# A change to a kernel

A Trainium2 kernel in raw Bass. Each change is traced through the code before it is run; then its result is given, and at the end why.

## The inputs

From the reference program:

~~~python
D_MODEL = 1024
BATCH = 1
SEQ = 512
DEPTH = 1
N_META = 16
D_MIX = 2 * D_MODEL
D_SSD = D_MIX // 2
SSD_HEAD_DIM = 64
SSD_HEADS = D_SSD // SSD_HEAD_DIM
SSD_GROUPS = 2
SSD_HEADS_PER_GROUP = SSD_HEADS // SSD_GROUPS
SSD_STATE = 128
SSD_CONV = 4
SSD_CHUNK = 256
D_XBC = D_SSD + 2 * SSD_GROUPS * SSD_STATE
D_S5 = D_MIX - D_SSD
S5_GROUP_WIDTH = 16
S5_GROUPS = D_S5 // S5_GROUP_WIDTH
S5_STATE = 64
D_FF = 4 * D_MODEL
D_IN_PROJ = D_SSD + D_XBC + SSD_HEADS + D_S5
NORM_EPS = 1e-5
DT_MIN = 0.001
DT_MAX = 0.1
_first_inputs = first_inputs
_narrow_inputs = first_inputs
DEPTH_2 = 2
CTX_LEN = 256
GRID_W = 64
CONV_DIM = 512
CONV_K = 31
NA_HEADS = 8
HEAD_DIM = 64
NA_DIM = NA_HEADS * HEAD_DIM
NA_KH_MAX = 8
NA_KW = 16
ROPE_THETA = 10000.0
FFN_DIM = 2816
FFN_CONV_K = 3
N_BRANCH = 2
EPS = 1e-6
GLU_END = 2 * CONV_DIM
QKV_END = GLU_END + 3 * NA_DIM
IN_DIM = QKV_END + N_BRANCH * D_MODEL
_drawn_inputs = setup_inputs
def setup_inputs(seed=0):
    out = dict(first_inputs(seed))
    for name, value in second_inputs(seed + 1).items():
        if name != "x":
            out[name + "_2"] = value
    return out
def setup_inputs(seed=0):
    import zlib
    import numpy as np
    out = dict(_drawn_inputs(seed))
    spreads = {}
    factors = {'lam_re': 6.675,
     'ctx_2': 2.748,
     'norm1_g_2': 8.0,
     'conv_dw_b_2': 8.0,
     'conv_ln_g_2': 8.0,
     'conv_ln_b_2': 8.0,
     'na_rpb_2': 8.0,
     'norm2_g_2': 6.392,
     'ffn_dw_b_2': 6.896,
     'final_norm_g_2': 2.837}
    for name, (base, spread) in spreads.items():
        noise = np.random.default_rng([zlib.crc32(name.encode()), seed]).standard_normal(out[name].shape)
        drawn = base * np.exp(spread * noise) if base else spread * noise
        out[name] = jnp.asarray(drawn.astype(out[name].dtype))
    for name, factor in factors.items():
        out[name] = (out[name] * factor).astype(out[name].dtype)
    return out
~~~

## The kernel

This version passes the check below. Parts that the changes do not touch are left out, as marked.

~~~python
import itertools
import math
import numpy as np
import concourse.bass as bass
import concourse.mybir as mybir
from concourse.alu_op_type import AluOpType as ALU
F32 = mybir.dt.float32
F32R = mybir.dt.float32r
ACT = mybir.ActivationFunctionType
AX = mybir.AxisListType
P = 128
DM = 1024
NT = DM // P
# ... lines 14 to 22 left out
LB = 8
NB = TM // LB
NB0 = N_META // LB
NPAIR = S5_G // 2
NBW = NB - 1
# ... lines 28 to 59 left out
    at = 0
# ... lines 61 to 70 left out
CONST = {"ident": 0, "ones": 128, "ones512": 256, "tri": 384, "rot": 512, "cos": 640, "sin": 1152, "keep": 1664}
NCONST = 1664 + NCH * CHUNK
class Steps:
    def __init__(self, sem, names, first=0):
        self.sem, self.names, self.n = sem, names, len(names)
# ... lines 76 to 82 left out
    def past(self, step, i=0, back=0):
        return (i + (self.first + CREDIT - back)) * self.n + self.names.index(step) + 1
def build(nc, A, out, ud, yd, pd):
    base, K = 16640, 1024
    def at(name, shape, offset, dt=F32):
        assert base + offset + int(np.prod(shape[1:])) * 4 <= 229368, name
        return nc.alloc_sbuf_tensor_at(name, shape, dt, offset=base + offset, align_bytes=4)
    def sem(name):
        return nc.alloc_semaphore(name)
    def steps(name, *names):
        s = Steps(sem(name), names)
        every_steps.append(s)
        return s
# ... lines 96 to 109 left out
    O_HH = O_X + 2 * XB
    O_HL = O_HH + 16 * K
# ... lines 112 to 118 left out
    O_M = O_V + NVEC * 4
# ... lines 120 to 122 left out
    O_KC = -(-(base + O_M + 832 + 256) // 64) * 64 - base
    kctx = at("kctx", [P, 4, CTX], O_KC)
    vctx = at("vctx", [P, 2, CONV], O_KC + 4 * K)
    SC = O_KC + 8 * K
    ps = nc.alloc_psum_tensor("ps", [P, 8, 512], F32)
    ident = cst[:, CONST["ident"]:CONST["ident"] + P]
# ... lines 129 to 131 left out
    rot = cst[:, CONST["rot"]:CONST["rot"] + P]
# ... lines 133 to 182 left out
    def split_hi(act, g, i=0, rb=0):
# ... lines 184 to 188 left out
        act.activation(whi[:, s], wraw[:, s], ACT.Copy).then_inc(hi_done[s], 1)
# ... lines 190 to 349 left out
    def norm_act(act, n, T, eps, split=True, shift=None, dst=None, sums=6, one=False, between=None):
# ... lines 351 to 353 left out
        if T > 512:
            act.wait_ge(n_row.sem, n_row.past("row", n))
            act.activation(flat(nrs[:, 0:T], T), ps[:, 6:8, 0:HALF], ACT.Copy).then_inc(n_root.sem, 1)
# ... lines 357 to 377 left out
    def raw_hi_act(act, n, kt, src, g, dst):
        act.activation(dst[:, kt, 0:SEQ], src(kt), ACT.Copy, scale=g(kt)).then_inc(n_hi.sem, 1)
# ... lines 380 to 387 left out
    def keep_busy(pe, bank, n):
        for _ in range(n):
            pe.matmul(ps[:, bank, 0:2 * P], ident, cst[:, 0:2 * P], start=True, stop=True)
# ... lines 391 to 406 left out
    def norm_rows_pe(pe, n, T):
        pe.wait_ge(n_rec.sem, n_rec.past("rec", n))
        for j, w in token_tiles(T):
            for lo, hi in [(j * P, j * P + w)] if T <= 512 or j != 2 else [(256, 264), (264, 384)]:
                bank, at0 = (7, 0) if T <= 512 else (6, 0) if lo < HALF else (7, HALF)
                last = pe.matmul(ps[:, bank, lo - at0:hi - at0], nst[0:w, 1, j:j + 1].to_broadcast([w, P]),
                                 ident[0:w, lo - j * P:hi - j * P], start=True, stop=True)
# ... lines 414 to 474 left out
                    lo=lambda pe, kt: pe.wait_ge(n_lo.sem, n_lo.past("lo", lo_before[NORM[name]] + kt)))
    TB = O_KC
# ... lines 477 to 479 left out
    zs = at("zs", [P, NT, SEQ], O_HL)
# ... lines 481 to 489 left out
    uk = at("uk", [P, 2, LB, NB], O_H + 4224)
    s_uw = [sem(f"s5_u_written{b}") for b in range(2)]
    s_conv = steps("conv", "conv")
    s_cz = sem("conv_pads_zero")
    s_dta, s_dtd = steps("dt_scalar", "exp", "ln"), steps("dt_vector", "absneg", "dt")
    s_xbc = steps("xbc_ready", "x")
# ... lines 496 to 503 left out
    def proj_act(act):
        for m in range(NT):
# ... lines 506 to 509 left out
            act.activation(uk[:, m % 2].rearrange("p k (a c) -> p a c k", a=2),
                           ps[:, 2 * s:2 * s + 2, 0:HALF].rearrange("p a (c k) -> p a c k", k=LB), ACT.Copy).then_inc(acc_free[s], 1)
# ... lines 512 to 527 left out
        for m in range(XBC_TILES):
# ... lines 529 to 531 left out
            act.activation(flat(cin[:, m % 2, 3:3 + TM], TM), acc(s, TM), ACT.Copy)
# ... lines 533 to 578 left out
    f_c, f_r = steps("ada_turned", "cols"), steps("ada_scalar", "rows", "ada")
# ... lines 580 to 591 left out
    def ada_rows(act, a):
# ... lines 593 to 595 left out
        for part in range(3):
            h = slice(32 * part + 32, 32 * part + 34)
            ins = act.activation(ar[h], ps[h, ada_bank(a), :], ACT.Copy)
# ... lines 599 to 601 left out
    def ada_cols(act, a):
        act.wait_ge(f_c.sem, f_c.past("cols", a))
        cols = ps[:, turned_bank(a), 0:24].rearrange("p (j a c) -> p a j c", j=4, a=3)
        act.activation(mod[:, :].rearrange("p l m c -> p (l m c)")[:, 24 * a:24 * a + 24].rearrange("p (a j c) -> p a j c", a=3, j=4),
                       cols, ACT.Copy).then_inc(f_r.sem, 1)
    def ada_turn(pe, a):
        pe.wait_ge(f_r.sem, f_r.past("rows", a))
        pe.wait_ge(f_r.sem, f_r.past("ada", a, 1))
        pick = ident[:, 32:].rearrange("p (a b) -> p a b", a=3)[:, :, 0:2]
# ... lines 611 to 614 left out
    def ada_dve(dve):
        dve.wait_ge(f_r.sem, f_r.past("ada", NT - 1))
        for l in range(2):
            b = colr(f"bada{l}", 48).unsqueeze(2).to_broadcast([P, 48, 2])
            dve.tensor_tensor(mod[:, l], mod[:, l], b, ALU.add)
        dve.drain()
        for l in range(2):
            for k, off in ((0, 8), (1, 32)):
                g = colr(f"n{k + 1}{l}", 8).unsqueeze(2).to_broadcast([P, 8, 2])
# ... lines 624 to 628 left out
    XS = O_HC + 16 * K
# ... lines 630 to 636 left out
    assert XS + 26624 == O_HH + K
    wd = at("wd", [P, 2, 16, CHUNK], O_H)
    d_pro, d_scal, d_exps = (steps("ssd_chunk_sums", "pro"), steps("ssd_scalars", "scal"), steps("ssd_decays", "exps"))
    d_xt, d_tb, d_bc, d_y, d_st = (steps("ssd_x_turned", "xt"), steps("ssd_b_turned", "tb"), steps("ssd_rows", "bc"),
                                   steps("ssd_y", "y"), steps("ssd_states", "st"))
    d_min, d_yv, d_xe, d_cb, d_wm, d_sv = (steps("ssd_clamped", "min"), steps("ssd_y_read", "yv"), steps("ssd_x_to_end", "xe"),
                                           steps("ssd_cb_masked", "cb"), steps("ssd_weights", "wm"), steps("ssd_state", "sv"))
    d_eb, d_w, d_bt, d_sd = (steps("ssd_growth", "eb"), steps("ssd_decayed", "w"), steps("ssd_b_kept", "bt"),
                             steps("ssd_state_decayed", "sd"))
    d_ce, d_gp, d_gd, d_sq = (steps("ssd_c_scaled", "ce"), steps("ssd_gated", "g"), steps("ssd_last_gated", "g"),
                              steps("ssd_squares", "sq"))
    d_ph, d_pp = sem("s5_phases_kept"), sem("s5_last_phases_kept")
    def chunk(c):
        return slice(c * CHUNK, (c + 1) * CHUNK)
    def heads_of(q):
        return slice(4 * q, 4 * q + 4)
    def group(g):
        return slice(8 * g, 8 * g + 8)
    def ssd_prologue_pe(pe):
        all_freed(pe, U_OUT1)
        pe.wait_ge(s_dtd.sem, s_dtd.past("dt"))
        for c in range(NCH):
            for k in range(2):
                pe.transpose(ps[:, 3, 64 + 32 * c + 16 * k:80 + 32 * c + 16 * k], ad[:, k, chunk(c)], ident[0:16, 0:16])
            end = (c + 1) * CHUNK - 1
            last = pe.matmul(ps[:, 3, 256 + 16 * c:272 + 16 * c], ad[:, 0, end:end + 1].to_broadcast([16, P]), ident[0:16, 0:16], start=True, stop=True)
        last.then_inc(d_pro.sem, 1)
    def ssd_turn_pe(pe, c):
        pe.wait_ge(s_xbc.sem, s_xbc.past("x", XBC_TILES - 1))
        pe.wait_ge(d_sv.sem, d_sv.past("sv", c, 1))
        for m in range(8):
            last = pe.transpose(ps[:, m // 4, (m % 4) * P:(m % 4 + 1) * P], xbc[:, m, chunk(c)], ident)
# ... lines 669 to 671 left out
        for g in range(2):
            if c < NCH - 1:
                last = pe.transpose(ps[:, 2, g * P:(g + 1) * P], xbc[:, 8 + g, chunk(c)], ident)
# ... lines 675 to 677 left out
    def ssd_rows_pe(pe, c, q):
# ... lines 679 to 681 left out
        for h in range(4):
            last = pe.matmul(ps[:, 4 + q % 2, h * P:(h + 1) * P], ident[0:16, 4 * q + h:4 * q + h + 1].to_broadcast([16, P]), ad[:, 0, chunk(c)],
# ... lines 684 to 752 left out
    def ssd_keep_act(act, c):
# ... lines 754 to 756 left out
        act.activation(btok[:, :], ps[:, 2, 0:256].rearrange("p (a b) -> p a b", a=2), ACT.Copy).then_inc(d_bt.sem, 1)
    def ssd_state_act(act, c):
        act.wait_ge(d_sv.sem, d_sv.past("sv", c - 1))
        act.wait_ge(d_y.sem, d_y.past("y", 2 * (c - 1) - 1))
        for h in range(16):
            last = act.activation(st[:, (c + 1) % 2, h], st[:, c % 2, h], ACT.Copy, scale=dca[:, c, h:h + 1])
# ... lines 763 to 792 left out
    def ssd_pool(pool):
# ... lines 794 to 798 left out
        for c in range(1, NCH):
            for g in range(2):
# ... lines 801 to 803 left out
                pool.tensor_tensor(ce[:, group(g)], eb[:, group(g)], xbc[:, 10 + g, chunk(c)].unsqueeze(1).to_broadcast([P, 8, CHUNK]),
# ... lines 805 to 811 left out
    def ssd_clamp_dve(dve, c, q):
        dve.wait_ge(d_bc.sem, d_bc.past("bc", 4 * (c - 1) + q))
        dve.tensor_tensor(wd[:, c % 2, heads_of(q)], ps[:, 4 + q % 2].rearrange("p (h l) -> p h l", h=4),
                          adt[:, c, 0, heads_of(q)].unsqueeze(2).to_broadcast([P, 4, CHUNK]), ALU.min).then_inc(d_min.sem, 1)
# ... lines 816 to 821 left out
    def ssd_x_dve(dve, c):
        dve.wait_ge(d_xt.sem, d_xt.past("xt", c))
        last = dve.tensor_tensor(xdt[:, :], ps[:, 0:2].rearrange("p a (h d) -> p (a h) d", d=HEAD),
                                 adt[:, c, 1].unsqueeze(2).to_broadcast([P, 16, HEAD]), ALU.mult)
        if c:
            dve.wait_ge(d_tb.sem, d_tb.past("tb", c))
            dve.tensor_tensor(cbm[:, :], ps[:, 2, 256:512].rearrange("p (a b) -> p a b", a=2),
                              tri.unsqueeze(1).to_broadcast([P, 2, CHUNK]), ALU.mult).then_inc(d_cb.sem, 1)
        dve.drain()
        if c < NCH - 1:
            if c == 0:
                dve.wait_ge(d_exps.sem, d_exps.past("exps"))
            last = dve.tensor_tensor(xe[:, :], xdt[:, :], dte[:, c].unsqueeze(2).to_broadcast([P, 16, HEAD]), ALU.mult)
# ... lines 835 to 844 left out
    def ssd_dve(dve):
# ... lines 846 to 854 left out
        for c in range(1, NCH):
# ... lines 856 to 868 left out
            for g in range(2):
                dve.wait_ge(d_w.sem, d_w.past("w", 2 * (c - 1) + g))
                w = wd[:, c % 2, group(g)]
                dve.tensor_tensor(w, w, cbm[:, g].unsqueeze(1).to_broadcast([P, 8, CHUNK]), ALU.mult).then_inc(d_wm.sem, 1)
# ... lines 873 to 927 left out
    e1, e2 = at("e1", [P, 2, LB + 1, NPAIR], O_HH + 13312), at("e2", [P, 2, LB + 1, NPAIR], SC + 47616)
    ej = at("ej", [P, 2, NPAIR, NBW], SC)
# ... lines 930 to 932 left out
    cab = at("cab", [P, 2, 2, 4, 9, 16], Z1 + 12672)
    ba = at("ba", [P, 2, 4, LB, 16], Z1 + 21888)
    bat = at("bat", [P, 2, 4, P], Z1 + 25984)
    mt = at("mt", [P, 2, 8, P], Z1 + 30080)
    t3 = at("t3", [P, 576], Z1 + 38272)
    assert Z1 + 38272 + 2304 <= O_HH
    spv = at("spv", [P, 2, 4, NBW - 1], O_KC)
    dec = at("dec", [P, 2, 2, 4, NBW], O_KC + 2048)
    Z2 = SC + 16640
    t1, t2, t4 = (at(f"t{n}", [P, 576], Z2 + z) for n, z in ((1, 0), (2, 2304), (4, 4608)))
    vv = at("vv", [P, 2, 4, NBW], Z2 + 6912)
    sv = at("sv", [P, 2, 4, NBW], Z2 + 8992)
# ... lines 945 to 952 stand in the diff
    assert Z2 + 32512 + base <= 229368 and Z2 + 28352 == SC + 44992
    def kept_views(k):
        o = 0
        views = []
        for r, n in ((2, 16), (2, 9), (2, 8), (1, 1)):
# ... lines 958 to 962 left out
    bbar, pw, pwr, m8 = kept_views(kept)
    s5bar, s5pw, s5pwr, s5m8 = kept_views(ks)
    s_5b = sem("s5_b_landed")
    s_5in, s_5c, s_kept, s_back = sem("s5_inputs"), sem("s5_c_landed"), sem("s5_tables_kept"), sem("s5_tables_back")
    s_u3 = [sem(f"s5_u_landed{b}") for b in range(3)]
# ... lines 968 to 975 stand in the diff
    s_m0 = sem("s5_zeroed")
    LR, LI, LS, X1, X8, TH, NN, RR, CN, SN, MG, M8, DEN, AM, CR, CI, Q1, Q2 = range(18)
    E8 = 18
    def q(k):
        return pm[:, k]
# ... lines 981 to 1000 left out
    def powers(dve, w):
        for a, n in ((1, 1), (2, 2), (4, 4)):
            ta, tb = (t[:, 0:n * NPAIR].rearrange("p (a b) -> p a b", a=n) for t in tp)
            b = tuple(w[:, r, a].unsqueeze(1).to_broadcast([P, n, NPAIR]) for r in range(2))
# ... lines 1005 to 1024 left out
    def s5_powers_dve(dve):
# ... lines 1026 to 1052 left out
        wide = lambda x: x.unsqueeze(2).to_broadcast([P, NPAIR, 16])
        cmul(dve, bbar[:, 0], bbar[:, 1], (bin5[:, 0], bin5[:, 1]), (wide(q(CR)), wide(q(CI))), ta, tb)
        powers(dve, pw)
        for k in range(LB):
            ins = dve.tensor_copy(pwr[:, :, k], pw[:, :, LB - 1 - k])
# ... lines 1058 to 1062 left out
        dve.tensor_copy(e2[:, :, 1], e1[:, :, LB])
        dve.drain()
        powers(dve, e2)
    def s5_phases(eng, c):
        pr = slice(8 * c, 8 * c + 8)
        ta, tb = (t[:, 0:512].rearrange("p (q a b) -> p q a b", q=8, a=LB) for t in tp)
        f = tuple(e2[:, r, 0:LB, pr].rearrange("p a q -> p q a").unsqueeze(3).to_broadcast([P, 8, LB, LB]) for r in range(2))
        b = tuple(e1[:, r, 0:LB, pr].rearrange("p b q -> p q b").unsqueeze(2).to_broadcast([P, 8, LB, LB]) for r in range(2))
        o = tuple(ej[:, r, pr, 0:LB * LB].rearrange("p q (a b) -> p q a b", a=LB) for r in range(2))
        cmul(eng, o[0], o[1], b, f, ta, tb)
        ins = eng.tensor_copy(ej[:, :, pr, LB * LB], e2[:, :, LB, pr])
        if c == PHASES_DVE - 1:
            ins.then_inc(d_ph, 1)
        elif c == 3:
            ins.then_inc(d_pp, 1)
    def s5_load(sp, i):
        if i >= 3:
            sp.wait_ge(f_y.sem, f_y.past("y", i - 3))
        for k in range(LB):
            sp.dma_start(u3[i % 3][16 * k:16 * k + 16], ud[i].rearrange("(g h) (k c) -> k h g c", g=8, k=LB)[k]).then_inc(s_u3[i % 3], 16)
    def s5_y_back(eng, i):
        eng.wait_ge(s_yw[i % 2], 128 * (i // 2 + 1))
        if i >= 2:
            eng.wait_ge(f_l.sem, f_l.past("lo", i - 2))
        eng.dma_start(yf[:, i % 2], yd[i % 2]).then_inc(s_yr[i], 16)
# ... lines 1088 to 1093 stand in the diff
            xx = tuple(v.unsqueeze(2).to_broadcast([P, 4, n, 16]) for v in x)
            ww = tuple(v.rearrange("p k q -> p q k").unsqueeze(3).to_broadcast([P, 4, n, 16]) for v in w)
            dve.tensor_tensor(ta, xx[0], ww[0], ALU.mult)
            dve.tensor_tensor(tb, xx[1], ww[1], ALU.mult)
            dve.tensor_tensor(tc, xx[0], ww[1], ALU.mult)
            dve.tensor_tensor(td, xx[1], ww[0], ALU.mult)
# ... lines 1100 to 1103 left out
            if neg:
                ins = dve.scalar_tensor_tensor(o[:, 1].rearrange("p q k h -> p (q k h)"), tc.rearrange("p q k h -> p (q k h)"),
                                               -1.0, td.rearrange("p q k h -> p (q k h)"), ALU.mult, ALU.subtract)
            else:
                ins = dve.tensor_tensor(o[:, 1], tc, td, ALU.add)
            dve.drain()
# ... lines 1110 to 1122 stand in the diff
        if i == 2 * PHASES_DVE:
            dve.wait_ge(d_pp, 1)
        n = 8 * NBW
        e = tuple(ej[:, r, pr].unsqueeze(1).to_broadcast([P, 2, 4, NBW]) for r in range(2))
        w = ps[:, 4:6, 0:4 * NBW].rearrange("p r (q c) -> p r q c", q=4)
        ta, tb = (t[:, 0:n].rearrange("p (r q c) -> p r q c", r=2, q=4) for t in (t1, t2))
        dve.tensor_tensor(ta, w, e[0], ALU.mult)
        dve.tensor_tensor(tb, w, e[1], ALU.mult).then_inc(f_v.sem, 1)
# ... lines 1131 to 1134 left out
        dve.tensor_tensor_scan(sv[:, :].rearrange("p r q c -> p (r q c)"), dec[:, i % 2].rearrange("p r q c -> p (r q c)"),
                               vv[:, :].rearrange("p r q c -> p (r q c)"), 0.0, ALU.mult, ALU.add)
        dve.drain()
        ta, tb = (t[:, 0:8 * (NBW - 1)].rearrange("p (r q c) -> p r q c", r=2, q=4) for t in (t1, t2))
        e = tuple(ej[:, r, pr, 1:].unsqueeze(1).to_broadcast([P, 2, 4, NBW - 1]) for r in range(2))
# ... lines 1140 to 1143 left out
        dve.tensor_tensor(spv[:, 1], tb[:, 0], ta[:, 1], ALU.add).then_inc(f_v.sem, 1)
        dve.drain()
    def s5_lo(dve, i):
        dve.wait_ge(f_h.sem, f_h.past("hi", i))
        dve.tensor_tensor(hlo[:, i], yf[:, i % 2], hhi[:, i].bitcast(F32), ALU.subtract).then_inc(f_l.sem, 1)
    def s5_begin_dve(dve):
        dve.memset(dec[:, :, :, :, 0], 0.0)
        dve.memset(mt[:, :], 0.0).then_inc(s_m0, 1)
# ... lines 1152 to 1159 stand in the diff
                s5_lo(dve, i - 2)
        s5_lo(dve, NT - 2)
        s5_lo(dve, NT - 1)
    def s5_bat_pe(pe, i):
        pe.wait_ge(f_tab.sem, f_tab.past("tab", i))
        pe.wait_ge(f_r.sem, f_r.past("ada", max([a for k, a in ADA_END.items() if k <= i - 3], default=2)))
        for r in range(2):
            for p in range(4):
                last = pe.transpose(ps[:, head_bank(i) + r, p * P:(p + 1) * P], ba[:, r, p].rearrange("p k h -> p (k h)"), ident)
# ... lines 1169 to 1180 stand in the diff
        pe.wait_ge(f_v.sem, f_v.past("rot", i, 1))
        pe.wait_ge(s_u3[i % 3], 128 * (i // 3 + 1))
        for p in range(4):
            for r in range(2):
                for g in range(2):
                    last = pe.matmul(ps[64 * g:64 * g + 64, 4 + r, p * NBW:(p + 1) * NBW],
                                     bat[:, r, p, 64 * g:64 * g + 64], u3[i % 3][:, 2 * p + g, 0:NBW], start=True, stop=True)
        last.then_inc(f_w.sem, 1)
    def s5_y_pe(pe, i, between):
        n = NBW - 1
        pe.wait_ge(f_v.sem, f_v.past("sp", i))
        pe.wait_ge(f_g.sem, f_g.past("g", i, 1))
        for p in range(4):
            for r in range(2):
                for half in range(2):
                    for g in range(2):
                        h = slice(64 * g, 64 * g + 64)
                        pe.matmul(ps[64 * half:64 * half + 64, 6 + g, p * n:(p + 1) * n],
                                  cab[h, i % 2, r, p, 1 + 4 * half:5 + 4 * half].rearrange("p k h -> p (k h)"), spv[h, r, p],
                                  start=p == 0 and r == 0, stop=False)
        between()
        pe.wait_ge(f_d[i % 2], 128 * (i // 2 + 1))
        for p in range(4):
            for g in range(2):
                for half in range(2):
                    last = pe.matmul(ps[64 * half:64 * half + 64, 6 + g, p * n:(p + 1) * n],
                                     mt[:, i % 2, 2 * p + g, 64 * half:64 * half + 64], u3[i % 3][:, 2 * p + g, NB0:], start=False, stop=p == 3)
        last.then_inc(f_y.sem, 1)
    def s5_pe(pe):
# ... lines 1210 to 1217 left out
        for i in range(NT):
# ... lines 1219 to 1232 left out
            if i in ADA_END:
                pe.wait_ge(f_a.sem, f_a.past("bat", min(i + 2, NT - 1)))
                if i == NT - 1:
                    keep_busy(pe, 1, 8)
                ada_turn(pe, ADA_END[i])
            more(7, 8)
    def head_bank(i):
# ... lines 1240 to 1261 stand in the diff
    def s5_y_out(eng, i):
        eng.wait_ge(f_g.sem, f_g.past("g", i))
        if i >= 2:
            eng.wait_ge(s_yr[i - 2], 16)
        for k in range(LB):
# ... lines 1267 to 1280 stand in the diff
                for g in range(U_GLU, U_GLU + R - 1):
                    split_hi(act, g)
                ada_cols(act, ADA_END[i])
            act.wait_ge(f_y.sem, f_y.past("y", i))
            if i >= 2:
                act.wait_ge(s_yw[i % 2], 128 * (i // 2))
            act.activation(yk[:, i % 2].rearrange("p (q g) c -> p g q c", g=2),
# ... lines 1288 to 1299 stand in the diff
                ada_cols(act, ADA_END[i])
        s5_hi(act, NT - 1)
    sgl = at("sgl", [P, 2, SEQ], SC + 16 * K)
    s5o = at("s5o", [P, NT, SEQ], SC)
    def glu_hi_pe(pe, kt):
        if kt == 1:
            pe.wait_ge(f_r.sem, f_r.past("ada", NT - 1))
        pe.wait_ge(f_h.sem, f_h.past("hi", kt))
    def glu_act(act):
        act.wait_ge(f_l.sem, f_l.past("lo", NT - 1))
# ... lines 1310 to 1328 left out
    def glu_dve(dve):
        n, src = NORM["s5"], lambda kt: s5o[:, kt]
        for m in range(NT):
# ... lines 1332 to 1335 left out
            ins = dve.scalar_tensor_tensor(s5o[:, m].rearrange("p (c k) -> p k c", k=LB), ps[:, s, :].rearrange("p (k c) -> p k c", k=LB),
                                           col("b_glu", m), sgl[:, m % 2].rearrange("p (k c) -> p k c", k=LB), ALU.add, ALU.mult)
# ... lines 1338 to 1385 left out
    m_v, m_h, m_l = steps("mlp_square", "v"), steps("mlp_hi", "hi"), steps("mlp_lo", "lo")
    rv = at("rv", [P, 2, SEQ], SC + 4 * K)
    def mlp_pe(pe):
        n = NORM["mlp"]
        def chunk(c, b, last=False):
# ... lines 1391 to 1397 left out
                    lo=lambda pe, kt: pe.wait_ge(m_l.sem, m_l.past("lo", c * 8 + (8 * b + kt))))
# ... lines 1399 to 1405 left out
    def mlp_act(act, context):
        act.dma_start(resc[:, :], A["ctxT"]).then_inc(s_c, 16)
        first = NORM["c0a"]
        def chunk(c):
            for m in range(8):
                act.wait_ge(acc_free[(U_FF + m) % R], read_out(U_FF + m, c, 4))
                act.wait_ge(m_l.sem, m_l.past("lo", c * 8 + m, 2))
# ... lines 1413 to 1415 left out
                act.activation(hhi[:, m], rv[:, m % 2], ACT.Copy).then_inc(m_h.sem, 1)
# ... lines 1417 to 1467 left out
    heads = [(at(f"qT{h}", [P, SEQ], SC + 8 * K * h), at(f"kT{h}", [P, 6 * P], SC + 8 * K * h + 2 * K),
              at(f"vT{h}", [P, 6, P], SC + 8 * K * h + 5 * K)) for h in range(4)]
    pex = at("pex", [P, 2, SEQ], O_HH)
    pT = at("pT", [P, 2, SEQ], O_HH + 4 * K)
    raw = at("raw", [P, 2, SEQ], O_HH + 12 * K)
    vraw = at("vraw", [P, SEQ], O_HL + 14 * K)
    biasb = at("biasb", [P, 4, 2, 2 * P], SC + 40 * K + 768)
    ct = at("ct", [P, SEQ], O_C + 4 * CONST["keep"])
    sm = at("sm", [P, 3, 4], SC + 48 * K + 768)
    lst = at("lst", [P, 2, 4], SC + 48 * K + 832)
    ahead = at("ahead", [P, 1], SC + 48 * K + 864)
    ub = at("ub", [P, 4, SEQ + 2 * PADT], SC + 32 * K)
    co = at("co", [P, 4, SEQ], O_HL)
    cn = at("cn", [P, 4, SEQ], SC + 32 * K)
    gs = at("gs", [P, 2, SEQ], O_HH + 8 * K)
    mhi = at("mhi", [P, NT, SEQ], SC, F32R)
    m1 = at("m1", [P, NT, SEQ], SC)
    mlo = at("mlo", [P, NT, SEQ], SC + 16 * K, F32R)
    gt = at("gt", [P, 2 * NT, SEQ], SC)
    mv = at("mv", [P, 2, SEQ], SC + 40 * K)
    fa = at("fa", [P, 2, 2, SEQ], SC)
    fs = at("fs", [P, 2, 2, SEQ], SC + 8 * K)
    h2hi = at("h2hi", [P, 8, SEQ + CTX], O_HH, F32R)
    h2lo = at("h2lo", [P, 8, SEQ + CTX], SC, F32R)
    xchi = at("xchi", [P, NT, CTX], O_KC, F32R)
    xclo = at("xclo", [P, NT, CTX], O_HL + 8 * K, F32R)
    f2 = at("f2", [P, 2, 2, SEQ + CTX], SC + 32 * K)
    g2 = at("g2", [P, 2, SEQ + CTX], SC + 24 * K)
    xkhi = at("xkhi", [P, NT, CTX], SC + 24 * K, F32R)
    xklo = at("xklo", [P, NT, CTX], O_HL + 8 * K, F32R)
    gv = at("gv", [P, 4, CTX], O_HH)
    lsq = at("lsq", [P, 4, SEQ], SC + 40 * K)
# ... lines 1500 to 1504 left out
    class Pass:
        def __init__(self, key, layer, lat, U):
# ... lines 1507 to 1517 left out
            def s(name, *names, passes):
                if name not in shared:
                    shared[name] = steps(name, *names)
# ... lines 1521 to 1535 left out
            self.f_a, self.f_v = s("ffn_a", "a", "g", passes=n_ffn), s("ffn_v", "h", "lo", passes=n_ffn)
# ... lines 1537 to 1560 left out
    def context_values_pe(pe, p):
        for j in range(4):
            pe.wait_ge(acc_free[(p.U + 4 + j) % R], read_out(p.U + 4 + j))
            for b in range(2):
                last = pe.transpose(ps[:, 4 + j // 2, (2 * (j % 2) + b) * P:(2 * (j % 2) + b + 1) * P], gv[:, j, b * P:(b + 1) * P], ident)
            if j % 2:
                last.then_inc(p.v_p.sem, 1)
    def kv_act(act, p, then):
# ... lines 1569 to 1571 left out
        for j in range(4):
            s, rnd = slot(p.U + j)
            act.wait_ge(unit_done[s], rnd + 2)
            act.activation(kctx[:, j], ps[:, s, 0:p.T], ACT.Copy).then_inc(acc_free[s], 1)
# ... lines 1576 to 1578 left out
        for j in range(4):
# ... lines 1580 to 1582 left out
            act.activation(gv[:, j], ps[:, s, 0:p.T], ACT.Copy).then_inc(acc_free[s], 1)
# ... lines 1584 to 1629 left out
    def pe_post(pe, p, g):
# ... lines 1631 to 1636 left out
        if k == "v":
            for b in range(p.T // P):
                last = pe.transpose(ps[:, 3, b * P:(b + 1) * P], vraw[:, b * P:(b + 1) * P], ident)
        else:
            last = pe.matmul(ps[:, 3, :], rot, raw[:, "qk".index(k), :], start=True, stop=True)
# ... lines 1642 to 1648 left out
    def scores_pe(pe, p, n):
# ... lines 1650 to 1654 left out
        for part in range(2 if p.lat else 1):
            for h in range(2):
                d = slice(64 * h, 64 * h + 64)
# ... lines 1658 to 1664 left out
    def turn_pe(pe, p, n):
# ... lines 1666 to 1669 left out
        for h in range(2):
            for b in range(p.nb):
                last = pe.transpose(ps[:, 6 + h, b * P:(b + 1) * P], pex[:, h, b * P:(b + 1) * P], ident)
        last.then_inc(p.a_turn.sem, 1)
    def values_pe(pe, p, n):
# ... lines 1675 to 1677 left out
        if j == 0:
# ... lines 1679 to 1681 left out
            elif hp:
                pe.wait_ge(p.o_v.sem, p.o_v.past("lo", hp - 1))
# ... lines 1684 to 1694 left out
    def mix_pe(pe, p):
# ... lines 1696 to 1699 left out
        elif p.l == 0:
# ... lines 1701 to 1734 left out
            pe.wait_ge(p.o_v.sem, p.o_v.past("lo", 3))
        for g in range(p.U + 30, p.U + 36):
            pe_unit(pe, g, 0, 0, xh, xal, p.T)
    def evac_act(act, p, g):
# ... lines 1739 to 1742 left out
        if k == "gate":
            if h % 4 == 0:
                act.wait_ge(p.a_pv.sem, p.a_pv.past("values", h // 4 * p.nj + p.nj - 1))
            act.activation(gt[:, h, 0:p.T], a, ACT.Sigmoid if g >= p.U + 30 else ACT.Copy).then_inc(acc_free[s], 1)
        elif k == "v":
            if h:
                act.wait_ge(p.x_v.sem, p.x_v.past("done", 3 * h - 1 if p.lat else h - 1))
            act.activation(bycol(vraw[:, 0:p.T]) if p.lat else vraw[:, 0:p.T], grid(a) if p.lat else a, ACT.Copy).then_inc(acc_free[s], 1)
        elif p.lat:
# ... lines 1752 to 1754 left out
            act.activation(raw[:, i], a, ACT.Copy, scale=DH ** -0.5 if k == "q" else 1.0).then_inc(acc_free[s], 1)
        else:
            o = heads[h][0][:, 0:p.T] if k == "q" else kctx[:, h]
            act.activation(o, a, ACT.Copy, scale=DH ** -0.5 if k == "q" else 1.0).then_inc(acc_free[s], 1)
        split_hi(act, g + R)
    def copied_act(act, p, n):
        act.wait_ge(p.a_turn.sem, p.a_turn.past("turned", n))
        act.wait_ge(p.a_pv.sem, p.a_pv.past("values", n, 1))
        act.activation(pT[:, :, 0:p.W], ps[:, 6:8, 0:p.W], ACT.Copy).then_inc(p.a_pt.sem, 1)
# ... lines 1764 to 1773 left out
    def scale_act(act, p, n):
        c = 2 * (n % 2)
        act.wait_ge(p.a_rec.sem, p.a_rec.past("rec", n))
        for h in range(2):
            x = pex[:, h, 0:p.W]
            ins = act.activation(x, x, ACT.Copy, scale=sm[:, 2, c + h:c + h + 1])
        ins.then_inc(p.a_sc.sem, 1)
    def out_hi_act(act, p, hp):
        src, o = ps[:, 2, 0:p.T], whole_of(p, hhi)[:, 4 + hp, 0:p.T]
        act.wait_ge(p.a_pv.sem, p.a_pv.past("values", hp * p.nj + p.nj - 1))
        act.activation(grid(o) if p.lat else o, bycol(src) if p.lat else src, ACT.Copy).then_inc(p.o_a.sem, 1)
# ... lines 1785 to 1787 left out
    def mix_act(act, p):
# ... lines 1789 to 1832 left out
        for m in range(4):
# ... lines 1834 to 1839 left out
            act.activation(hhi[:, m, 0:T], cn[:, m, 0:T], ACT.Copy).then_inc(p.c_h.sem, 1)
# ... lines 1841 to 1972 left out
    def conv_row_pe(pe, p):
        pe.wait_ge(p.c_r.sem, p.c_r.past("rec"))
        for j in range(p.T // P):
            last = pe.matmul(ps[:, (p.U + 3) % R, j * P:(j + 1) * P], lst[:, 1, j:j + 1].to_broadcast([P, P]), ident, start=True, stop=True)
        last.then_inc(p.c_p.sem, 1)
    def mix_pool(pool, p):
# ... lines 1979 to 1984 left out
        for k in range(1, p.taps):
            if p.U + 11 + k < p.U + 40:
                split_lo(pool, p.U + 11 + k)
            for m in range(2):
                o = co[:, m, 0:T]
                pool.drain()
                pool.tensor_tensor(ct[:, 0:T], ub[:, m, k:k + T], colr(f"dw{l}", 1, k * 4 + m).to_broadcast([P, T]), ALU.mult)
# ... lines 1992 to 2046 left out
                pe.wait_ge(p.c_lo.sem, p.c_lo.past("lo", 0))
# ... lines 2048 to 2065 left out
                pe.wait_ge(p.c_lo.sem, p.c_lo.past("lo", kt - 1))
                for j in range(R - 1):
                    lo_part(j, kt - 1)
            pe.wait_ge(p.c_lo.sem, p.c_lo.past("lo", 3))
# ... lines 2070 to 2086 left out
    def merge_act(act, p, then=None):
# ... lines 2088 to 2092 left out
        for m in range(NT):
# ... lines 2094 to 2096 left out
            act.activation(mhi[:, m, 0:p.T], merged(p, m), ACT.Copy).then_inc(p.m_h.sem, 1)
# ... lines 2098 to 2125 left out
    def ffn_pe(pe, p, q):
        for U, D, t0, n in ffn_units(p):
# ... lines 2128 to 2132 left out
            elif not t0:
                pe_quad(pe, U, 0, 0, xah, xal, p.T, **normed(p.key + "b"))
            loop(pe, (D - up) // R, lambda i: [pe_unit(pe, up + j, i, 1, xah, xal, p.T, more=more) for j in range(4)])
            ready = dict(hi=lambda pe, kt: pe.wait_ge(p.f_h.sem, p.f_h.past("hi", t0 + kt)),
                         lo=lambda pe, kt: pe.wait_ge(p.f_v.sem, p.f_v.past("lo", t0 + kt)))
            if q and t0 + n == FF2_TILES:
                last_down_pe(pe, D, n, p.T, ready)
            elif q:
# ... lines 2141 to 2160 left out
        hi, lo = h2hi[:, :, SEQ:], h2lo[:, :, SEQ:]
# ... lines 2162 to 2200 left out
        add = lambda j: add_unit_dve(dve, D + R + j, 0, 0, R + j, p.res, p.T, p.modv(5))
# ... lines 2202 to 2208 left out
                lo=lambda pe, kt: pe.wait_ge(p.m_l.sem, p.m_l.past("lo", kt)))
# ... lines 2210 to 2249 left out
    def ffn_act(act, p, q):
# ... lines 2251 to 2253 left out
        for U, D, t0, n in ffn_units(p):
            def hi(m):
                act.wait_ge(p.f_v.sem, p.f_v.past("h", t0 + m))
                act.activation(h[:, m, 0:W], gated[:, m % 2, 0:W], ACT.Copy).then_inc(p.f_h.sem, 1)
            for m in range(n):
                t, j = t0 + m, m % 2
                for k, name in enumerate("ag"):
# ... lines 2261 to 2263 left out
                    act.wait_ge(p.f_v.sem, p.f_v.past("h", t, 2))
# ... lines 2265 to 2269 left out
                    ins.then_inc(p.f_a.sem, 1)
                    split_hi(act, g + R)
                act.wait_ge(acc_free[(U + 2 * m + 1) % R], read_out(U + 2 * m + 1))
                act.wait_ge(p.f_v.sem, p.f_v.past("h", t, 2))
# ... lines 2274 to 2279 left out
            elif p.after is None or t0 + n < FF2_TILES:
# ... lines 2281 to 2283 left out
    def ffn_dve(dve, p, q):
# ... lines 2285 to 2287 left out
        for U, D, t0, n in ffn_units(p):
            def gate(m):
# ... lines 2290 to 2293 left out
                dve.tensor_tensor(gated[:, j, 0:W], f[:, j, 1] if q else fs[:, j, 0, 0:T], f[:, j, 0, 0:W], ALU.mult).then_inc(p.f_v.sem, 1)
                dve.wait_ge(p.f_h.sem, p.f_h.past("hi", t0 + m))
                dve.tensor_tensor(hl[:, m, 0:W], gated[:, j, 0:W], h[:, m, 0:W].bitcast(F32), ALU.subtract).then_inc(p.f_v.sem, 1)
            for m in range(n):
                t, j = t0 + m, m % 2
                for k, name in enumerate("ag"):
                    s = slot(U + 2 * m + k)[0]
                    dve.wait_ge(p.f_a.sem, p.f_a.past(name, t))
# ... lines 2302 to 2315 left out
            elif p.after is None or t0 + n < FF2_TILES:
# ... lines 2317 to 2337 left out
        add = lambda m: add_unit_dve(dve, p.U + 44 + m, 0, 0, m, p.res, p.T, p.modv(2))
# ... lines 2339 to 2364 left out
    with nc.Block() as block:
        @block.sync
        def _(sp):
            sp.dma_start(pm[:, 0:3], A["s5_lam"]).then_inc(s_5in, 16)
            for h in range(4):
                sp.dma_start(xin[:, 2 * h:2 * h + 2], A["x0T"][:, 2 * h:2 * h + 2]).then_inc(s_in[h], 16)
            def load(g, row, i=0, rb=0):
                s = g % R
                if whole(g - R):
                    sp.wait_ge(unit_done[s], slot(g, i, rb)[1] + 1)
                elif g >= R:
                    sp.wait_ge(lo_done[s], freed_round(g, i, rb))
                sp.dma_start(wraw[:, s], A["stream"][row]).then_inc(landed[s], 16)
            def segment(g, row, n):
                loop(sp, n // R, lambda i: [load(g + j, i * R + (row + j), i, 1) for j in range(R)])
# ... lines 2380 to 2383 left out
            sp.dma_start(bin5[:, :], A["s5_bc"][:, 0:2]).then_inc(s_5b, 16)
            sp.dma_start(cst[:, 256:], A["consts"][:, 256:]).then_inc(s_more, 16)
            segment(R, R, U_OUT1 - R)
            sp.wait_ge(e_pv.sem, e_pv.past("kept"))
            sp.wait_ge(e_pa.sem, e_pa.past("mag"))
            sp.dma_start(pd, kept[:, :]).then_inc(s_kept, 16)
            segment(U_OUT1, U_OUT1, R)
            def unit_worked(sp, g):
                s, rnd = slot(g)
                sp.wait_ge(unit_done[s], rnd + 2)
            def load_ada(u):
                s, rnd = ada_slot(u)
                if u < ADA_RAW:
                    sp.wait_ge(lo_done[s], rnd)
                    sp.dma_start(wraw[:, s], A["w_ada"][u]).then_inc(landed[s], 16)
                    return
                if rnd:
                    sp.wait_ge(ada_used, u - ADA_RAW - RA + 1)
                else:
                    unit_worked(sp, U_OUT1 + R + (s - U_OUT1) % R)
                sp.dma_start(wada[:, s], A["w_ada"][u]).then_inc(ada_landed[s], 16)
# ... lines 2405 to 2407 left out
            sp.wait_ge(s_kept, 16)
            sp.wait_ge(n_lo.sem, n_lo.past("lo", 2 * NT - 1))
            sp.wait_ge(d_sq.sem, d_sq.past("sq", NCH - 2))
            sp.dma_start(ks[:, :], pd).then_inc(s_back, 16)
            sp.dma_start(cc5[:, :], A["s5_bc"][:, 2:4]).then_inc(s_5c, 16)
            sp.wait_ge(n_sum.sem, n_sum.past("sum", NORM["ssd"]))
            sp.dma_start(d5[:, :], A["s5_d"]).then_inc(s_5c, 16)
            for b in range(2):
                sp.wait_ge(s_uw[b], 16 * (NT // 2))
            for i in range(2):
                s5_load(sp, i)
            for u in range(ADA_SSD, ADA_RAW):
                load_ada(u)
            for i in range(NT):
                a = ADA_SSD + ADA_HEAD + 8 * i
                for j in range(8):
                    if i + 1 < NT:
                        load_ada(a + j)
                    if j == 3 and i + 2 < NT:
                        s5_load(sp, i + 2)
                if i == NT - 3:
                    segment(U_GLU, U_GLU, R)
            s5_y_out(sp, NT - 1)
            s5_y_back(sp, NT - 1)
# ... lines 2432 to 2439 left out
            for kt in range(0, NT, 2):
                sp.wait_ge(n_fin.sem, n_fin.past("fin", NT + kt + 1))
                sp.dma_start(out[:, kt:kt + 2], res[:, kt:kt + 2]).then_inc(s_out, 16)
            sp.wait_ge(s_out, 16 * (NT // 2))
        @block.tensor
        def _(pe):
# ... lines 2446 to 2456 left out
            add_pe(pe, U_GLU, 4, hhi, hlo, SEQ, hi=lambda pe, kt: glu_hi_pe(pe, kt),
                   lo=lambda pe, kt: pe.wait_ge(f_l.sem, f_l.past("lo", kt)))
# ... lines 2459 to 2461 left out
            for p in passes:
# ... lines 2463 to 2472 left out
                elif p.l == 0:
# ... lines 2474 to 2477 left out
                           lo=lambda pe, kt: pe.wait_ge(p.m_l.sem, p.m_l.past("lo", kt)))
# ... lines 2479 to 2487 left out
        def _(act):
# ... lines 2489 to 2509 left out
            for p in passes:
# ... lines 2511 to 2517 left out
                elif p.l == 0:
# ... lines 2519 to 2526 left out
        def _(dve):
# ... lines 2528 to 2538 left out
            for m in range(R):
                add_unit_dve(dve, U_OUT1 + m, 0, 0, m, res, SEQ, r=r)
            dve.wait_ge(s_back, 16)
            dve.wait_ge(s_5c, 32)
            s5_tables(dve, 0)
# ... lines 2544 to 2550 stand in the diff
            s5_dve(dve)
            ada_dve(dve)
            glu_dve(dve)
            out2_dve(dve)
            mlp_dve(dve, passes[0])
            for p in passes:
# ... lines 2557 to 2563 left out
                elif p.l == 0:
# ... lines 2565 to 2572 left out
        def _(pool):
            for g in range(R):
                split_lo(pool, g)
            pool_units(pool, U_U, 2)
            split_lo(pool, U_DT + R)
            pool_units(pool, U_XBC, 5)
# ... lines 2579 to 2584 stand in the diff
            pool_units(pool, U_GLU, (N_B1 - U_GLU) // R - 1)
            for p in passes:
                if p.key == "c1":
                    pool_units(pool, p.U, 2)
                else:
                    mix_pool(pool, p)
# ... lines 2591 to 2595 left out
def consts():
    c = np.zeros((P, NCONST), np.float32)
    i = np.arange(P)
    c[:, CONST["ident"]:][:, :P] = np.eye(P)
# ... lines 2600 to 2608 left out
    c[:, CONST["rot"]:][:, :P] = r
# ... lines 2610 to 2712 left out
    for m, (lo, hi) in MIX.items():
# ... lines 2714 to 2754 left out
~~~

## The check

Each version is built for the chip and then run in the instruction-level simulator with its race detector on. The run must end, and the outputs must be finite and agree with the reference within bounds. A version can fail by a data race, a semaphore race, a deadlock, NaN or inf, wrong values, a read of memory that it has not written, or a refusal by the build. The simulator fills memory that was never written with NaN and refuses most reads of bytes that still belong to an earlier tile.

## Change 1, to the kernel above

~~~diff
--- before.py
+++ after.py
@@ -945,8 +945,8 @@
     u3a = at("u3a", [P, 2, 8, NB], Z2 + 11072)
     u3b = at("u3b", [P, 8, NB], Z2 + 30400)
     u3 = [u3a[:, 0], u3a[:, 1], u3b[:, :]]
-    ka = at("ka", [16, 8, LB, 16], Z2 + 15296)
-    dd = at("dd", [16, 8, 16], Z2 + 19392)
+    ka = [at("ka0", [16, 8, LB, 16], Z2 + 15296), at("ka1", [16, 8, LB, 16], O_HL + 12 * K)]
+    dd = at("dd", [16, 2, 8, 16], O_KC + 6208)
     d5 = at("d5", [16, S5_G], Z2 + 19904)
     yk = at("yk", [P, 2, 8, SEQ // 8], Z2 + 20160)
     yf = at("yf", [P, 2, SEQ], Z2 + 24256)
@@ -968,8 +968,7 @@
     s_yw = [sem(f"s5_y_written{b}") for b in range(2)]
     s_yr = [sem(f"s5_y_landed{i}") for i in range(NT)]
     e_pa, e_pv = steps("s5_param_scalar", "step", "mag", "sin"), steps("s5_param_vector", "ls", "angle", "kept")
-    f_tab, f_ka, f_v, f_l = (steps("s5_tables", "tab"), steps("s5_diagonal", "ka"), steps("s5_scan", "rot", "sp"),
-                             steps("s5_lo", "lo"))
+    f_tab, f_v, f_l = steps("s5_tables", "tab"), steps("s5_scan", "rot", "sp"), steps("s5_lo", "lo")
     f_hd, f_w, f_y = steps("s5_head", "bat", "k"), steps("s5_states", "w"), steps("s5_output", "y")
     f_a, f_g, f_h = steps("s5_head_copied", "bat", "kac"), steps("s5_gelu", "g"), steps("s5_hi", "hi")
     f_d = [sem(f"s5_kernel_moved{b}") for b in range(2)]
@@ -1088,6 +1087,8 @@
     def s5_tables(dve, i):
         pr = slice(4 * i, 4 * i + 4)
         dve.wait_ge(f_hd.sem, f_hd.past("k", i, 1))
+        dve.tensor_tensor(dd[:, i % 2], ident[0:16, 0:16].unsqueeze(1).to_broadcast([16, 8, 16]),
+                          d5[:, 8 * i:8 * i + 8].unsqueeze(2).to_broadcast([16, 8, 16]), ALU.mult)
         b = cab[:, i % 2]
         def product(o, n, x, w, neg):
             ta, tb, tc, td = (t[:, 0:4 * n * 16].rearrange("p (q k h) -> p q k h", q=4, k=n) for t in (t1, t2, t3, t4))
@@ -1110,13 +1111,6 @@
             return ins
         product(ba, 8, (s5bar[:, 0, pr], s5bar[:, 1, pr]), (s5pwr[:, 0, :, pr], s5pwr[:, 1, :, pr]), False)
         product(b, 9, (cc5[:, 0, pr], cc5[:, 1, pr]), (s5pw[:, 0, :, pr], s5pw[:, 1, :, pr]), True).then_inc(f_tab.sem, 1)
-    def s5_diagonal(dve, i):
-        dve.tensor_tensor(dd[:, :], ident[0:16, 0:16].unsqueeze(1).to_broadcast([16, 8, 16]),
-                          d5[:, 8 * i:8 * i + 8].unsqueeze(2).to_broadcast([16, 8, 16]), ALU.mult)
-        dve.drain()
-        dve.wait_ge(f_a.sem, f_a.past("kac", i))
-        dve.tensor_tensor(ka[:, :, 0], ka[:, :, 0], dd[:, :], ALU.add).then_inc(f_ka.sem, 1)
-        dve.drain()
     def s5_scan(dve, i):
         pr = slice(4 * i, 4 * i + 4)
         dve.wait_ge(f_w.sem, f_w.past("w", i))
@@ -1152,8 +1146,6 @@
     def s5_dve(dve):
         for i in range(NT):
             s5_scan(dve, i)
-            if i + 1 < NT:
-                s5_diagonal(dve, i + 1)
             if i + 2 < NT:
                 s5_tables(dve, i + 2)
             if i >= 2:
@@ -1169,12 +1161,17 @@
         last.then_inc(f_hd.sem, 1)
     def s5_k_pe(pe, i):
         pe.wait_ge(f_a.sem, f_a.past("kac", i, 1))
+        def lags(p, r):
+            for g in range(2):
+                h = slice(64 * g, 64 * g + 64)
+                last = pe.matmul(ps[0:16, head_bank(i) + 2 + g, p * P:(p + 1) * P], ba[h, r, p, LB - 1],
+                                 cab[h, i % 2, r, p, 0:8].rearrange("p k h -> p (k h)"), start=r == 0, stop=r == 1)
+            return last
         for p in range(4):
-            for r in range(2):
-                for g in range(2):
-                    h = slice(64 * g, 64 * g + 64)
-                    last = pe.matmul(ps[0:16, head_bank(i) + 2 + g, p * P:(p + 1) * P], ba[h, r, p, LB - 1],
-                                     cab[h, i % 2, r, p, 0:8].rearrange("p k h -> p (k h)"), start=r == 0, stop=r == 1)
+            lags(p, 0)
+            for g in range(2):
+                pe.matmul(ps[0:16, head_bank(i) + 2 + g, p * P:p * P + 16], ident[0:16, 0:16], dd[:, i % 2, 2 * p + g], start=False, stop=False)
+            last = lags(p, 1)
         last.then_inc(f_hd.sem, 1)
     def s5_w_pe(pe, i):
         pe.wait_ge(f_a.sem, f_a.past("bat", i))
@@ -1240,22 +1237,22 @@
         return 0 if i else 4
     def s5_bat_act(act, i):
         b = head_bank(i)
+        for r in range(2):
+            act.activation(dec[:, i % 2, r, :, 1:], s5m8[:, 4 * i:4 * i + 4].unsqueeze(2).to_broadcast([P, 4, NBW - 1]), ACT.Copy)
         act.wait_ge(f_hd.sem, f_hd.past("bat", i))
         act.activation(bat[:, :], ps[:, b:b + 2].rearrange("p r (q m) -> p r q m", q=4), ACT.Copy).then_inc(f_a.sem, 1)
     def s5_kernel_act(act, i):
         b = head_bank(i)
         act.wait_ge(f_hd.sem, f_hd.past("k", i))
-        if i:
-            act.wait_ge(f_d[(i - 1) % 2], 128 * ((i - 1) // 2 + 1))
-        act.activation(ka[:, :].rearrange("p (q g) k h -> p g q (k h)", g=2),
-                       ps[0:16, b + 2:b + 4].rearrange("p g (q m) -> p g q m", q=4), ACT.Copy)
-        for r in range(2):
-            ins = act.activation(dec[:, i % 2, r, :, 1:], s5m8[:, 4 * i:4 * i + 4].unsqueeze(2).to_broadcast([P, 4, NBW - 1]), ACT.Copy)
-        ins.then_inc(f_a.sem, 1)
+        if i >= 2:
+            act.wait_ge(f_d[i % 2], 128 * (i // 2))
+        act.activation(ka[i % 2][:, :].rearrange("p (q g) k h -> p g q (k h)", g=2),
+                       ps[0:16, b + 2:b + 4].rearrange("p g (q m) -> p g q m", q=4), ACT.Copy).then_inc(f_a.sem, 1)
     def s5_move(act, i):
-        act.wait_ge(f_ka.sem, f_ka.past("ka", i))
+        act.wait_ge(f_a.sem, f_a.past("kac", i))
         for k in range(LB):
-            act.dma_start(mt[16 * k:16 * k + 16, i % 2, :, 16 * k:], ka[:, :, 0:LB - k].rearrange("p g k h -> p g (k h)")).then_inc(f_d[i % 2], 16)
+            act.dma_start(mt[16 * k:16 * k + 16, i % 2, :, 16 * k:],
+                          ka[i % 2][:, :, 0:LB - k].rearrange("p g k h -> p g (k h)")).then_inc(f_d[i % 2], 16)
     def s5_hi(act, i):
         act.wait_ge(s_yr[i], 16)
         act.activation(hhi[:, i], yf[:, i % 2], ACT.Copy).then_inc(f_h.sem, 1)
@@ -1267,14 +1264,11 @@
             eng.dma_start(yd[i % 2].rearrange("(g h) (k c) -> k h g c", g=8, k=LB)[k], yk[16 * k:16 * k + 16, i % 2]).then_inc(s_yw[i % 2], 16)
     def s5_act(act):
         act.wait_ge(s_m0, 1)
-        s5_bat_act(act, 0)
-        s5_kernel_act(act, 0)
-        s5_move(act, 0)
-        s5_bat_act(act, 1)
-        s5_kernel_act(act, 1)
+        for i in range(2):
+            s5_bat_act(act, i)
+            s5_kernel_act(act, i)
+            s5_move(act, i)
         for i in range(NT):
-            if i + 1 < NT:
-                s5_move(act, i + 1)
             if i in ADA_END:
                 ada_rows(act, ADA_END[i])
             if i == NT - 1:
@@ -1288,12 +1282,10 @@
                            ps[:, 6:8, 0:4 * (NBW - 1)].rearrange("p g (q c) -> p g q c", q=4), ACT.Gelu).then_inc(f_g.sem, 1)
             if i + 2 < NT:
                 s5_bat_act(act, i + 2)
-            if i + 1 < NT:
-                s5_y_out(act, i)
-            else:
+                s5_kernel_act(act, i + 2)
+                s5_move(act, i + 2)
+            elif i == NT - 1:
                 split_hi(act, U_GLU + R - 1)
-            if i + 2 < NT:
-                s5_kernel_act(act, i + 2)
             if i:
                 s5_hi(act, i - 1)
             if i in ADA_END and i + 1 < NT:
@@ -2544,7 +2536,6 @@
             for m in range(R, NT - 1):
                 add_unit_dve(dve, U_OUT1 + m, 0, 0, m, res, SEQ, r=r)
             dve.drain()
-            s5_diagonal(dve, 0)
             s5_tables(dve, 1)
             add_unit_dve(dve, U_OUT1 + NT - 1, 0, 0, NT - 1, res, SEQ, r=r)
             dve.drain()
@@ -2579,6 +2570,7 @@
             ssd_pool(pool)
             pool_units(pool, U_OUT1, 1)
             for i in range(NT - 1):
+                s5_y_out(pool, i)
                 s5_y_back(pool, i)
             for g in range(U_GLU, U_GLU + R):
                 split_lo(pool, g)
~~~

### Trace

1. Hunks in order.
 - 945: `ka` becomes two buffers, `ka0` at Z2+15296 and `ka1` at `O_HL + 12 * K`. `dd` becomes `[16, 2, 8, 16]` at `O_KC + 6208`.
 - 968: steps `f_ka` is dropped.
 - 1088: `s5_tables` writes `dd[:, i % 2]`.
 - 1110 and 1152: `s5_diagonal` and its calls go.
 - 1169: `s5_k_pe` adds `dd` by matmul into banks `head_bank(i) + 2 + g`.
 - 1240: the `dec` fill moves from `s5_kernel_act` to the top of `s5_bat_act`; `ka[i % 2]` is used; `s5_move` waits on `kac`.
 - 1267 and 1288: Act order changes; `s5_y_out` leaves Act.
 - 2544: the `s5_diagonal(dve, 0)` call goes.
 - 2579: Pool issues `s5_y_out` for i = 0..6.

2. Does `dd` overlap `dec` or `spv`? TM is 512+16 = 528, so NB = 66 and NBW = 65. `spv` has 2·4·64 floats, 2048 bytes. `dec` has 2·2·4·65 floats, 4160 bytes, ending at O_KC+6208. `dd` takes 1024 bytes to 7232, below the 8K region's end. Other tenants of O_KC placed under `TB` are in lines left out, but `s5_tables(dve, 0)` runs after the first out1 sums, which come after the SSD. No conflict is visible.

3. Is `dd` ordered with its reader? DVE writes it, and `product` contains `dve.drain()` before the instruction that raises `f_tab`. `s5_bat_pe` waits `f_tab.past("tab", i)` ahead of `s5_k_pe(i)` on the same PE queue. For reuse, tables(i) waits `f_hd.past("k", i, 1)`, so k(i-1), and hence k(i-2), has finished. `d5` is covered by `dve.wait_ge(s_5c, 32)`, which is both DMAs in full. Closed.

4. Is the matmul sum right? `ident[0:16, 0:16]` has K=16, `dd[:, i % 2, 2 * p + g]` is [16,16], and the output is columns p·128..p·128+15, which is k = 0. The evacuation maps bank g, block q to group 2q+g, matching `dd`'s index. `lags(p, 0)` has start, the `dd` matmul adds onto set bits, and `lags(p, 1)` adds. The next p's start clears bits, not data. The arithmetic is the same as before.

5. Are the row tiles safe? For g = 1, `lags` uses rows 64..127 into bank head+3, and the `dd` matmul uses rows 0..15 into that bank and quadrant. The Trainium skill's PSUM page says TensorE writes from different row tiles into one bank × quadrant can collide, measured within one tiling mode. Here K=64 and K=16 may be different modes, which the Trainium skill does not settle. A possible bank conflict stays open.

6. Does `ka1` collide with `hlo`? It covers 4096 bytes at O_HL+12K, where the last two of eight 2 KiB tiles would sit if `hlo` starts at O_HL (its line is left out). The last `ka1` reader is move(7). PE y(7) waits `f_d[1]` ≥ 512, Act waits y(7) before issuing `s5_hi(act, 6)`, and `s5_lo(6)` waits hi 6. So that overwrite is ordered. The first write, kernel_act(1), follows k(1) in banks 2 and 3; the out1 read order on PE is left out, and nothing printed contradicts it.

7. `ka` reuse: kernel_act(2) waits `f_d[0]` ≥ 128, so move 0 is complete; kernel_act(7) waits `f_d[1]` ≥ 384, so moves 1, 3, 5 are. Move(i) waits `kac` i, raised by the activation itself. `mt[i % 2]` is rewritten by move(i+2) after Act waited y(i). Closed.

8. `dec` reuse: bat_act(i+2) writes `dec[:, i % 2]` after Act waited y(i), which needs `f_v` sp(i), after scan(i) read it. For i = 0 the destination is ordered with the memset by `s_m0`, raised on the `mt` memset after the `dec` one. Whether the earlier `dec` memset is complete at that time rests on DVE's sequence; this is the smaller question.

9. What of the source, `s5m8`? It comes from `kept_views(ks)`, filled by `sp.dma_start(ks[:, :], pd).then_inc(s_back, 16)`. In the old order the fill stood after `act.wait_ge(f_hd.sem, f_hd.past("k", i))`, which needs PE k(0), hence `f_tab` 0, hence DVE past `dve.wait_ge(s_back, 16)`. The fill now precedes even `f_hd.past("bat", i)`. At i = 0 the Act stream is `act.wait_ge(s_m0, 1)`, then the activation reading `s5m8[:, 0:4]`.

10. Does `s_m0` imply `s_back`? The DVE tail is fully printed from `dve.wait_ge(s_back, 16)` to `s5_dve(dve)`: tables(0), out1 sums, tables(1), a sum, a drain. No `s5_begin_dve` is in it, and the new `s5_dve` body holds none. So `s5_begin_dve` must sit in the left-out lines before the wait, and `s_m0` rises without the reload having landed.

11. Could another chain reach Act? SP issues the `ks` DMA and goes on to later DMAs without waiting on `s_back`; the Trainium skill's DMA page says two DMAs are not ordered by queue, and only the full increment shows that data landed. The DVE is the only printed waiter on `s_back`. Act's early lines are left out; the old order gave them no need of such a wait. For i = 1 the fill follows bat(0), so only the first trip is exposed: two activations, r = 0 and 1, read `ks` with nothing printed ordering them after the DMA write.

12. Pool's `s5_y_out`: g(i) precedes, `s_yr[i-2]` guards `yd`, and `s5_y_back(i)` waits 128·(i//2+1), met by Pool's own eight DMAs. Act waits `s_yw[i % 2]` ≥ 128·(i//2) before rewriting `yk`. SP's i = 7 follows g(7), which needed 384 on `s_yw[1]`. Closed.

13. Deadlock: Act at trip i waits k(i+2), which needs tables(i+2) after scan(i); the old loop also waited k(i+2) in that trip. `s5_y_back(i)` waits lo(i-2), which needs hi(i-2), issued by Act at trip i-1. No cycle appears.

14. Weighing. The first fault met is the hoisted `dec` fill at i = 0: an Act read of `ks` against the reload DMA, unordered by any printed semaphore. It would be reported as a race, unless a hidden Act wait covers it. The row-tile matter in step 5 is only possible and falls in the same class. The forecast is a data race.

Verdict before the run: it fails with a data race (chance of passing: 22 in 100).

### Result

The version failed with a data race.

~~~text
RaceCondition: Single-core race (core 0)
READ(ks_107) without proper synchronization with prior op WRITE(ks_107) that updates s5_tables_back to 16, but this READ only waited on s5_tables_back >= 0. The prior op is SDMA packets on HWDGE queue of SP (qSPDynamicHW) engines 0,1,2,3,4,5,6,7,8,9,10,11,12,13,14,15 (#81 on engine 0).
Prior Instruction I-434 :  SP DMACopy wait:S[ssd_squares]>=8 out=[dt.float32@ks_107_set:[[2144, 128], [1, 2144]]] in=[dt.float32@s5_p_set:[[2144, 128], [1, 2144]]] queue=qSPDynamicHW mode=Copy oob_is_err=True cce_op=AluOpType.bypass single_packet=False ant_dge_precooked=True  update:S[s5_tables_back]+=16
Current Instruction I-14260 : ACT Activation wait:S[s5_zeroed]>=1 out=[dt.float32@dec_115_set+1:[[1040, 128], [65, 4], [1, 64]]] in=[dt.float32@ks_107_set+2112:[[2144, 128], [1, 4], [0, 64]], 0, 1, 0] func=ActivationFunctionType.Copy 
~~~

## Trying a fix

Steps 9 to 11 found this: `dec_115` filled from `ks_107` after only `s5_zeroed`>=1, while I-434 raises `s5_tables_back` to 16. The fill needs an edge from that reload; the existing `bat` wait supplies it through `f_tab`, as the old order did, without another semaphore wait.

~~~diff
--- before.py
+++ after.py
@@ -1238,7 +1238,7 @@
     def s5_bat_act(act, i):
         b = head_bank(i)
+        act.wait_ge(f_hd.sem, f_hd.past("bat", i))
         for r in range(2):
             act.activation(dec[:, i % 2, r, :, 1:], s5m8[:, 4 * i:4 * i + 4].unsqueeze(2).to_broadcast([P, 4, NBW - 1]), ACT.Copy)
-        act.wait_ge(f_hd.sem, f_hd.past("bat", i))
         act.activation(bat[:, :], ps[:, b:b + 2].rearrange("p r (q m) -> p r q m", q=4), ACT.Copy).then_inc(f_a.sem, 1)
     def s5_kernel_act(act, i):
~~~

PE raises `bat` 0 only after `f_tab` 0, which DVE raises after `dve.wait_ge(s_back, 16)`, so both fills follow the reload. The `bat` copy still comes after them and orders the scan. No count or space changes and no cycle appears, since the next activation had this wait already. The remaining risk is a hidden fault at `ka1`, at `dd` in the shared O_KC region, or in the mixed row tiles; the printed orders speak against the first two. Chance of passing: 80 in 100.

The patched version stopped with an error in the simulator.

~~~text
RuntimeError: Attempt to update semaphore #190 s5_y_written1 but it's being used by a software dma
~~~

### A second try, on top of the first

The race on `ks_107` is no longer reported; a fault that it hid now shows. The message refuses an update of semaphore #190, `s5_y_written1`, because a software DMA uses it. The change moved `s5_y_out` for i = 0..6 from Act to Pool, where the Trainium skill's DMA page puts software descriptor generation. SP still issues i = 7, and 7 % 2 = 1, so `s_yw[1]` receives Pool's increments for i = 1, 3, 5 and then SP's hardware-generated ones. `s_yw[0]` has only Pool's, which fits its absence from the message. Before the change Act and SP shared it, both hardware-generated. A repair must give each `s_yw` one kind of issuer. Pool issuing i = 7 too keeps every count. Each `s_yr[i]`, `f_d` and `s_u3` already has one issuer.

~~~diff
--- before.py
+++ after.py
@@ -2420,5 +2420,4 @@
                 if i == NT - 3:
                     segment(U_GLU, U_GLU, R)
-            s5_y_out(sp, NT - 1)
             s5_y_back(sp, NT - 1)
             segment(U_GLU + R, U_GLU + R, N_B1 - U_GLU - R)
@@ -2573,4 +2572,5 @@
                 s5_y_out(pool, i)
                 s5_y_back(pool, i)
+            s5_y_out(pool, NT - 1)
             for g in range(U_GLU, U_GLU + R):
                 split_lo(pool, g)
~~~

All increments of `s_yw` now come from Pool, and `s_yw[1]` still ends at 512, for which SP's `s5_y_back` waits. `s_yr[5]` guards `yd` as before. The new risk is a deadlock: Pool waits for g(7) before it splits the `U_GLU` units. Act's printed steps on those units before g(7) are high splits, which likely need no low split of them. Values, or a later fault still hidden, such as one at `ka1`, carry the remaining risk. Chance of passing: 79 in 100.

The patched version passed the check.

The passing run confirms both repairs together; neither hunk of the second try was run alone, and nothing was run on a chip. The patch cures both faults. It gives up the early `dec` fill at every i, though step 11 finds only the first trip exposed, and Pool's `U_GLU` splits now wait for g(7). That Act needs no such split before g(7) was a guess at left-out lines; the run ended without a deadlock.

## Why change 1 failed

Two rules decide. By the Trainium skill's DMA page, only a DMA's full increment shows that its data has landed; before the change, the fill's wait for `f_hd.past("k", i)` supplied that at i = 0 through DVE. The second rule is read from the simulator's refusal: a semaphore that a software DMA uses takes no update from a hardware-generated DMA. The message does not name the refused update; SP's i = 7 is the only printed one from outside Pool. Act and SP, both hardware-generated, kept to that before.

No printed line gives a chip any other ordering for the first fault, so it could fill `dec` for the first scan with whatever `ks` held before the reload; this was not run. What a chip does with the shared `s_yw[1]` was not shown either.

The trace in hindsight. Step 9 decided the first fault, with step 10 showing that `s_m0` is raised without the reload. The hidden Act wait left open in step 11 is settled: there was none on `s5_tables_back`.

Step 12 says "Closed" too early. Its counts hold, but it passes over who issues: SP's i = 7 shares `s_yw[1]` with Pool's software DMAs, and the second run stopped there.

Step 8 looks for an order that is not needed in "the destination is ordered with the memset": `dec[:, :, :, :, 0]` is column 0, while the fill writes `1:`, so the bytes are disjoint and its "smaller question" is empty.

Step 10 places `s5_begin_dve` in left-out lines by exclusion; the first message fits this, since the read had waited for `s5_zeroed` without any order after the reload. Steps 2 and 6 rest on left-out lines too. Step 5's row tiles are in the patched version too; its pass in the simulator leaves the chip question open.

To carry over. When an instruction is hoisted above a semaphore wait, check what that wait gave its inputs and its output, at the first trip above all: a buffer reloaded by DMA may have been covered only through another engine's wait. When a DMA moves to another engine, check who else increments its semaphore.
